# A change to a kernel

A Trainium2 kernel in raw Bass. Each change is traced through the code before it is run; then its result is given, and at the end why.

## The inputs

From the reference program:

~~~python
D_MODEL = 1024
BATCH = 1
SEQ = 512
DEPTH = 2
DEC_BATCH = 1
DEC_SEQ = 64
PAST_LEN = 512
CHUNK = 64
PLE_DIM = 256
HEAD_DIM = 64
NORM_EPS = 1e-6
NEG_BIG = -1e30
TINY = 1e-30
Q_BLOCK = 128
D_FF = 2816
MLA_HEADS = 6
MLA_Q_LORA = 256
MLA_KV_LORA = 128
MLA_NOPE = 64
MLA_ROPE = 32
MLA_V = 64
ROPE_BASE = 10000.0
SWA_HEADS = 6
SWA_KV_HEADS = 2
SWA_WINDOW = 128
SWA_WIN_CHUNKS = SWA_WINDOW // CHUNK
HG_HEADS = 4
HG_KEY = 64
HG_VAL = 64
MLA_IN = MLA_Q_LORA + MLA_KV_LORA + MLA_ROPE
SWA_IN = (SWA_HEADS + 2 * SWA_KV_HEADS) * HEAD_DIM
HG_IN = HG_HEADS * (2 * HG_KEY + 2 * HG_VAL)
D_IN = MLA_IN + SWA_IN + HG_IN
D_MIX = MLA_HEADS * MLA_V + SWA_HEADS * HEAD_DIM + HG_HEADS * HG_VAL
kernel_name = 'hybrid_mla_swa_hgrn2_streaming_step'
_drawn_inputs = setup_inputs
def setup_inputs(seed: int = 0) -> dict:
    key = jax.random.key(seed)
    ks = jax.random.split(key, 40)
    it = iter([ks[j] for j in range(40)])
    nrm = lambda shape, scale: jax.random.normal(next(it), shape, jnp.float32) * scale
    gain = lambda shape: 1.0 + 0.05 * jax.random.normal(next(it), shape, jnp.float32)
    return {
        'x_prompt': nrm((BATCH, SEQ, D_MODEL), 1.0),
        'x_sample': nrm((DEC_BATCH, DEC_SEQ, D_MODEL), 1.0),
        'p_prompt': nrm((DEPTH, BATCH, SEQ, PLE_DIM), 1.0),
        'p_sample': nrm((DEPTH, DEC_BATCH, DEC_SEQ, PLE_DIM), 1.0),
        'cache_mla_ckv': nrm((DEPTH, DEC_BATCH, PAST_LEN, MLA_KV_LORA), 1.0),
        'cache_mla_krope': nrm((DEPTH, DEC_BATCH, PAST_LEN, MLA_ROPE), 1.0),
        'cache_swa_k': nrm((DEPTH, DEC_BATCH, SWA_WINDOW, SWA_KV_HEADS, HEAD_DIM), 1.0),
        'cache_swa_v': nrm((DEPTH, DEC_BATCH, SWA_WINDOW, SWA_KV_HEADS, HEAD_DIM), 1.0),
        'state_hgrn': nrm((DEPTH, DEC_BATCH, HG_HEADS, HG_KEY, HG_VAL), 0.5),
        'ffn1_norm': gain((DEPTH, D_MODEL)),
        'ffn1_up': nrm((DEPTH, D_MODEL, 2 * D_FF), D_MODEL ** -0.5),
        'ffn1_down': nrm((DEPTH, D_FF, D_MODEL), D_FF ** -0.5),
        'mix_norm': gain((DEPTH, D_MODEL)),
        'w_in': nrm((DEPTH, D_MODEL, D_IN), D_MODEL ** -0.5),
        'mla_q_norm': gain((DEPTH, MLA_Q_LORA)),
        'mla_w_uq': nrm((DEPTH, MLA_Q_LORA, MLA_HEADS * (MLA_NOPE + MLA_ROPE)), MLA_Q_LORA ** -0.5),
        'mla_kv_norm': gain((DEPTH, MLA_KV_LORA)),
        'mla_w_ukv': nrm((DEPTH, MLA_KV_LORA, MLA_HEADS * (MLA_NOPE + MLA_V)), MLA_KV_LORA ** -0.5),
        'swa_sinks': nrm((DEPTH, SWA_HEADS), 0.5),
        'hg_lb_logits': nrm((DEPTH, HG_HEADS * HG_KEY), 0.5),
        'hg_out_norm': gain((DEPTH, HG_VAL)),
        'w_out': nrm((DEPTH, D_MIX, D_MODEL), D_MIX ** -0.5),
        'ffn2_norm': gain((DEPTH, D_MODEL)),
        'ffn2_up': nrm((DEPTH, D_MODEL, 2 * D_FF), D_MODEL ** -0.5),
        'ffn2_down': nrm((DEPTH, D_FF, D_MODEL), D_FF ** -0.5),
        'ple_norm': gain((DEPTH, D_MODEL)),
        'ple_gate': nrm((DEPTH, D_MODEL, D_MODEL), D_MODEL ** -0.5),
        'ple_proj': nrm((DEPTH, PLE_DIM, D_MODEL), PLE_DIM ** -0.5),
        'final_norm': gain((D_MODEL,)),
    }
def setup_inputs(seed=0):
    import zlib
    import numpy as np
    out = dict(_drawn_inputs(seed))
    spreads = {}
    factors = {'mla_q_norm': 8.0, 'swa_sinks': 8.0, 'hg_out_norm': 3.408, 'ple_norm': 4.861}
    for name, (base, spread) in spreads.items():
        noise = np.random.default_rng([zlib.crc32(name.encode()), seed]).standard_normal(out[name].shape)
        drawn = base * np.exp(spread * noise) if base else spread * noise
        out[name] = __import__('jax').numpy.asarray(drawn.astype(out[name].dtype))
    for name, factor in factors.items():
        out[name] = (out[name] * factor).astype(out[name].dtype)
    return out
~~~

## The kernel

This version passes the check below. Parts that the changes do not touch are left out, as marked.

~~~python
from contextlib import ExitStack
import numpy as np
import concourse.bass as bass
from concourse import mybir
F32 = mybir.dt.float32
F32R = mybir.dt.float32r
U8 = mybir.dt.uint8
ALU = mybir.AluOpType
ACT = mybir.ActivationFunctionType
AX = mybir.AxisListType
P = 128
DEPTH, D_MODEL, D_FF = 2, 1024, 2816
PROMPT, SAMPLE, PAST = 512, 64, 512
TOK = PROMPT + SAMPLE
HALF = TOK // 2
# ... lines 16 to 20 left out
MLA_SCALE = (NOPE + ROPE) ** -0.5
SWA_SCALE = 64 ** -0.5
# ... lines 23 to 30 left out
W_IN = ("f0", "f1", "q0", "q1", "i0", "i1", "ckv", "kr", "cq0", "cq1", "swk", "swv", "g0", "g1",
        "swq0", "swq1", "swq2", "spare")
BESIDE = {"ckv": ("V0", "V1"), "kr": ("K0", "K1"), "cq0": ("D0", "D1"), "cq1": ("L0", "L1"), "swk": ("L2", "L3"),
          "swv": ("L4", "L5"), "g0": ("L6", "L7"), "g1": ("H0", "L8"), "swq0": ("L9", "L10"),
          "swq1": ("L11", "L12"), "swq2": ("L13", "H1")}
# ... lines 36 to 43 left out
def plan():
    chunks, uses, last_use = {}, {}, []
    def use(name):
        uses[name] = len(uses)
    def chunk(name, *made):
# ... lines 49 to 51 left out
        last_use.append(len(uses) - 1)
# ... lines 53 to 61 left out
    for name in W_IN:
        if name == "spare":
            chunks[name] = len(chunks)
            last_use.append(len(uses) - 1)
# ... lines 66 to 74 left out
        if name == "g0":
            use("swv.turn")
    for m in range(KD):
        chunk(f"out{m}")
    ffn("ffn2")
    for half in range(2):
        chunk(f"proj{half}", *(f"proj{half}.{m}" for m in range(4)))
        for m in range(4):
            chunk(f"gate{4 * half + m}")
            if half == 0 and m == 0:
                use("ple.norm")
    assert len(chunks) % W_SLOTS == 0
    return chunks, uses, last_use
CH, US, LAST = plan()
N_CH = len(CH)
# ... lines 90 to 96 stand in the diff
    pair, v = divmod(u, VARIANTS)
    return ("swa" if pair < 3 else "mla"), pair % 3, v
def unit_keys(u):
    kind, _, v = unit(u)
    if kind == "swa":
        return (128, 256, 256, 256, 192)[v]
    return (128, 256, 384, 512, PAST + SAMPLE)[v]
def unit_tiles(u):
    kind, _, v = unit(u)
    if kind == "swa":
        return ((0,), (0, 1), (1, 2), (2, 3), (4, 5))[v]
    return ((0,), (0, 1), (0, 1, 2), (0, 1, 2, 3), (4, 5, 6, 7, 8))[v]
def opens_mla_pair(u):
    return u < UNITS and u % VARIANTS == 0 and unit(u)[0] == "mla"
# ... lines 111 to 116 stand in the diff
        uses["s", u] = len(uses)
    return uses
X = score_uses()
S_USES = len(X) // 2
assert len(X) % 2 == 0
def out_tile(pair):
    return (pair + 3) % 6
class Event:
    def __init__(self, ctx, nc, name, per, seed=0):
        self.sem = ctx.enter_context(nc.semaphore(name))
        self.per, self.seed = per, seed
    def at(self, layer, count, more=0):
        return layer * self.per + (count + self.seed) + more
def hybrid_step(nc, x_t, p_t, w_all, uq, ukv, par_d, logits_d, cos_sin, ident_d, ones_d, head_ones_d, comb_d,
# ... lines 131 to 133 left out
    with ctx:
# ... lines 135 to 162 left out
        head_ones = place("head_ones", [P, P])
# ... lines 164 to 167 left out
        eps = place("eps", [P, 1])
# ... lines 169 to 197 left out
        tmp = place("tmp", [P, 2, TOK], at=hid_at)
# ... lines 199 to 229 left out
        ps = ctx.enter_context(nc.psum_tensor("ps", [P, 8, 512], F32))
        def slot(u):
            return ps[:, bank(u):bank(u) + 2, 0:HALF]
        def bank(u):
            return 2 * (u % (2 if beside_hgrn(u) else 4))
        def beside_hgrn(u):
            return US["ckv"] <= u <= US["swq2"]
        def hg_bank(name):
            return 4 + 2 * (STEPS.index(name) % 2)
        def hg_flat(name):
            b0 = hg_bank(name)
            return ps[:, b0:b0 + 2, :].rearrange("p a n -> p (a n)")
        def hg_chunks(b0, first, count):
            at = 64 * (first - 4 if first >= 4 else first)
            bank_no = b0 + (1 if first >= 4 else 0)
            return ps[:, bank_no, at:at + 64 * count]
        def blocks64(ap):
            return ap.rearrange("p (c t) -> p c t", t=HG_CHUNK)
        def halves(ap):
            return ap.rearrange("p (a n) -> p a n", a=2)
        def ev(name, per, seed=0):
            return Event(ctx, nc, name, per, seed)
# ... lines 252 to 255 left out
        drained = ev("drained", N_US, 4)
# ... lines 257 to 276 left out
        c_norm = ev("c_norm", 5)
# ... lines 278 to 287 left out
        V_ready = ev("V_ready", 2)
        kd_turned = ev("kd_turned", 2)
        kdT_ready = ev("kdT_ready", 2)
        half_made = ev("half_made", 18)
        dS_made = ev("dS_made", 2)
        S_ready = ev("S_ready", 2 * N_HG)
        lv_diff = ev("lv_diff", 24)
        lv_exp = ev("lv_exp", 12)
        lv_qk = ev("lv_qk", 24)
        A_made = ev("A_made", 14)
        A_taken = ev("A_taken", 14)
# ... lines 299 to 306 stand in the diff
        k_placed = ev("k_placed", 2)
        s_made = [ev(f"s_made{i}", S_USES) for i in range(2)]
        s_free = [ev(f"s_free{i}", 2 * S_USES, 2) for i in range(2)]
        scored = ev("scored", UNITS)
        bound_done = ev("bound_done", UNITS)
        exp_done = ev("exp_done", UNITS // 2)
        recip_done = ev("recip_done", UNITS)
        id_ready = ev("id_ready", UNITS)
        turned = ev("turned", UNITS)
        probT_ready = ev("probT_ready", UNITS)
        pv_done = ev("pv_done", UNITS)
# ... lines 318 to 327 left out
        out_flat = ps[:, 4:6, :].rearrange("p a n -> p (a n)")[:, 0:TOK]
        block = ctx.enter_context(nc.Block())
        def exp_wait(engine, layer, u):
            if unit(u)[0] == "swa":
                engine.wait_ge(exp_done.sem, exp_done.at(layer, u + 1))
            else:
                slot_wait(engine, layer, X["s", u])
        def slot_wait(engine, layer, x):
            engine.wait_ge(s_free[x % 2].sem, s_free[x % 2].at(layer, 2 * (x // 2 + 1)))
        def made_wait(engine, layer, x):
            engine.wait_ge(s_made[x % 2].sem, s_made[x % 2].at(layer, x // 2 + 1))
        def s_pair(x):
            return ps[:, 2 * (x % 2):2 * (x % 2) + 2, :]
        def s_flat(x):
            return s_pair(x).rearrange("p a n -> p (a n)")
        def by_itself(engine):
            engine.sem_inc(passed.sem, 1)
# ... lines 345 to 348 left out
        def _(sp):
# ... lines 350 to 356 left out
            with sp.Fori(0, DEPTH) as L:
# ... lines 358 to 368 left out
                sp.wait_ge(made.sem, made.at(L, US["swq2"] + 1))
# ... lines 370 to 374 left out
                sp.wait_ge(c_norm.sem, c_norm.at(L, 5))
# ... lines 376 to 378 left out
                sp.wait_ge(drained.sem, drained.at(L, US["swq2"] + 1))
# ... lines 380 to 388 left out
                by_itself(sp)
# ... lines 390 to 399 left out
        def _(act):
            act.dma_start(h[:, :, :], x_t).then_inc(x_in.sem, 16)
            act.dma_start(par[:, :], par_d[DEPTH]).then_inc(x_in.sem, 16)
            for dst, src in ((cs[:, :], cos_sin), (ident[:, :], ident_d), (ones[:, :], ones_d),
                             (head_ones[:, :], head_ones_d), (comb[:, :, :], comb_d), (dist[:, :], dist_d),
# ... lines 405 to 415 left out
            def root(layer, use, scale, out, k):
                act.wait_ge(made.sem, made.at(layer, US[use] + 1))
                act.activation(halves(out), slot(US[use]), ACT.Sqrt, bias=eps[:, 0:1], scale=scale) \
# ... lines 419 to 429 left out
            def ffn(L, f):
                for g, pairs in enumerate(FF_GROUPS):
                    c0, u0 = CH[f"{f}.{g}.up0"], US[f"{f}.{g}.up0"]
                    j0 = hid_before(f, g)
                    def two_pairs(i, c, u, tile, first):
                        for pr in range(2):
# ... lines 436 to 440 left out
                            act.wait_ge(drained.sem, drained.at(L, ug + 1, i * 4))
# ... lines 442 to 460 left out
                    for m in range(KD):
                        step(L, d0 + m)
                        act.wait_ge(drained.sem, drained.at(L, v0 + m + 1))
# ... lines 464 to 466 left out
            def mixer_inputs(L):
                for name in W_IN:
# ... lines 469 to 471 left out
                    if name == "q0":
                        act.wait_ge(drained.sem, drained.at(L, US["f1"] + 1))
                        act.activation(fx[:, :, :], fx[:, :, :], ACT.Exp, scale=-1.0).then_inc(f_exp.sem, 1)
                    if name == "i0":
                        act.wait_ge(drained.sem, drained.at(L, US["q1"] + 1))
# ... lines 477 to 492 left out
                    if name == "swq0":
                        head_out(L, 0)
                        act.wait_ge(drained.sem, drained.at(L, US["g1"] + 1))
# ... lines 496 to 498 left out
                    if name == "swv":
                        act.wait_ge(c_norm.sem, c_norm.at(L, 2))
# ... lines 501 to 505 left out
                act.wait_ge(O_out.sem, O_out.at(L, 4))
                act.activation(tmp[:, 0:2, :], hk[:, :, :], ACT.Square).then_inc(O_sq.sem, 1)
# ... lines 508 to 522 left out
            def head_out(L, j):
# ... lines 524 to 527 left out
                ins.then_inc(O_out.sem, 2)
            def project(L, pr):
                act_k, act_n, act_e, act_c, act_v = (X[i, pr] for i in "KNECV")
                values = mv[pr % 2]
                made_wait(act, L, act_k)
                act.activation(kT[0:64, 1, 0:1024], s_flat(act_k)[64:P, :], ACT.Copy) \
                   .then_inc(s_free[act_k % 2].sem, 1)
                made_wait(act, L, act_n)
                act.activation(halves(qT[0:64, 1, :]), s_pair(act_n)[64:P, :, 0:HALF], ACT.Copy) \
                   .then_inc(s_free[act_n % 2].sem, 1)
                made_wait(act, L, act_e)
                for a in range(2):
                    act.activation(kT[0:64, a, 1024:], s_pair(act_e)[64 * a:64 * a + 64, 0, 0:64], ACT.Copy)
                act.activation(values[0:64, 8, :], s_pair(act_e)[0:64, 1, 0:P], ACT.Copy) \
                   .then_inc(s_free[act_e % 2].sem, 2)
                made_wait(act, L, act_c)
                act.activation(halves(qT[64:96, 1, :]), s_pair(act_c)[96:P, :, 0:HALF], ACT.Copy) \
                   .then_inc(s_free[act_c % 2].sem, 1)
                made_wait(act, L, act_v)
                act.activation(values[:, 0:8, :].rearrange("p (a t) v -> p a (t v)", a=2), s_pair(act_v), ACT.Copy) \
                   .then_inc(s_free[act_v % 2].sem, 2)
            def softmax_exp(L, u):
                kind, pr, v = unit(u)
                b, x, nk = u % 2, X["s", u], unit_keys(u)
# ... lines 552 to 555 left out
                for a in range(1 if v == 4 else 2):
                    if kind == "swa":
                        ins = act.activation(prob[:, b, a, 0:nk + 1], score[:, b, a, 0:nk + 1], ACT.Exp,
                                             bias=stat[:, b, 2 + a:3 + a], scale=SWA_SCALE,
# ... lines 560 to 562 left out
                    elif v < 4:
                        act.activation(prob[:, b, a, 0:nk], s_pair(x)[:, a, 0:nk], ACT.Exp,
                                       bias=stat[:, b, 2 + a:3 + a], scale=MLA_SCALE,
                                       accum_out=stat[:, b, 4 + a:5 + a]).then_inc(s_free[x % 2].sem, 1)
                    else:
                        act.activation(flat[:, 0:nk], s_flat(x)[:, 0:nk], ACT.Exp, bias=stat[:, b, 2:3],
                                       scale=MLA_SCALE, accum_out=stat[:, b, 4:5]).then_inc(s_free[x % 2].sem, 2)
            def copy_t(L, u):
# ... lines 571 to 574 left out
                if v == 4:
                    act.activation(probT[0:64, u % 2, 1, 0:P], ps[0:64, 7, 0:P], ACT.Copy)
                    act.activation(probT[:, u % 2, 0, 0:P * (n - 1)], ps[:, 6, 0:P * (n - 1)], ACT.Copy) \
                       .then_inc(probT_ready.sem, 1)
                else:
                    act.activation(probT[:, u % 2, :, 0:P * n], ps[:, 6:8, 0:P * n], ACT.Copy) \
                       .then_inc(probT_ready.sem, 1)
            def outputs(L, pair):
                act.wait_ge(pv_done.sem, pv_done.at(L, VARIANTS * (pair + 1)))
                if pair == 3:
                    act.wait_ge(O_norm.sem, O_norm.at(L, 3))
                act.activation(hid_hi[:, out_tile(pair), :], out_flat, ACT.Copy).then_inc(att_hi.sem, 1)
# ... lines 587 to 596 stand in the diff
                    if u and u % VARIANTS == 0:
# ... lines 598 to 603 stand in the diff
                        softmax_exp(L, u + 3)
                    if u == HEAD_HI:
                        act.wait_ge(O_norm.sem, O_norm.at(L, 4))
                        act.activation(hid_hi[:, 6:8, :], hk[:, :, :], ACT.Copy).then_inc(O_hi.sem, 1)
                outputs(L, PAIRS - 1)
            with act.Fori(0, DEPTH) as L:
                ffn(L, "ffn1")
                mixer_inputs(L)
                attention(L)
                for m in range(KD):
                    step(L, CH[f"out{m}"])
                    act.wait_ge(drained.sem, drained.at(L, US[f"out{m}"] + 1))
# ... lines 616 to 618 left out
                for half in range(2):
                    step(L, CH[f"proj{half}"])
                    for m in range(4 * half, 4 * half + 4):
# ... lines 622 to 624 left out
                        act.wait_ge(drained.sem, drained.at(L, US[f"gate{m}"] + 1))
# ... lines 626 to 631 left out
            act.activation(halves(r[:, :]), slot(0), ACT.Sqrt, bias=eps[:, 0:1]).then_inc(root_done.sem, 1)
        @block.vector
        def _(dve):
            dve.memset(eps[:, :], EPS).then_inc(drained.sem, 4)
# ... lines 636 to 644 left out
            def inverse(layer, use, roots, out, early=None):
                dve.wait_ge(root_done.sem, root_done.at(layer, roots))
                if early is None:
                    dve.reciprocal(out, out).then_inc(drained.sem, 1)
                    dve.wait_ge(drained.sem, drained.at(layer, US[use] + 1))
# ... lines 650 to 652 left out
            def scaled(layer, u, out, more=0):
                dve.wait_ge(made.sem, made.at(layer, u + 1, more * 4))
                return dve.tensor_tensor(out, slot(u), halves(r[:, :]), ALU.mult)
# ... lines 656 to 683 left out
            def ffn(L, f):
                roots = 1 if f == "ffn1" else 5
                for g, pairs in enumerate(FF_GROUPS):
                    c0, u0 = CH[f"{f}.{g}.up0"], US[f"{f}.{g}.up0"]
                    j0 = hid_before(f, g)
                    def two_pairs(i, c, u, tile, first):
                        for pr in range(2):
# ... lines 691 to 695 left out
                            scaled(L, ug, halves(gate[:, pr, :]), i).then_inc(drained.sem, 1)
                            if not (first and pr == 0):
                                step(L, c + 2 * pr + 1, i)
                            scaled(L, ug + 1, halves(val[:, pr, :]), i) \
                                .then_inc(drained.sem, 2 if first and pr == 0 else 1)
                            j = j0 + tile + pr
                            dve.wait_ge(drained.sem, drained.at(L, ug + 2, i * 4))
# ... lines 703 to 717 left out
                    def down(m, q, i):
                        dve.wait_ge(made.sem, made.at(L, v0 + q + 1, i * 4))
                        dve.scalar_tensor_tensor(halves(h[:, m, :]), slot(v0 + q), 0.5, halves(h[:, m, :]),
                                                 ALU.mult, ALU.add).then_inc(drained.sem, 1)
# ... lines 722 to 768 left out
            def mixer_inputs(L):
                for name in W_IN:
# ... lines 771 to 789 left out
                    if name == "f1":
                        inverse(L, "mix.norm", 2, r[:, :], 2)
                        for j in range(2):
                            scaled(L, US[f"f{j}"], halves(fx[:, j, :])).then_inc(drained.sem, 1 + j)
                        continue
                    u = US[name]
                    if name[0] in "qgi":
                        dst = {"q": hq, "g": hg, "i": vT}[name[0]][:, int(name[1]), :]
                        scaled(L, u, halves(dst)).then_inc(drained.sem, 1)
                        if name == "g0":
                            turned_values(L)
                    elif name == "swv":
                        scaled(L, u, halves(swvT[:, :])).then_inc(drained.sem, 1)
                    elif name == "ckv":
                        to_parts(L, u, ckv, PROMPT + PAST)
                    elif name == "kr":
                        scaled(L, u, halves(kr[:, :])).then_inc(drained.sem, 1)
                        dve.wait_ge(drained.sem, drained.at(L, u + 1))
                        dve.tensor_tensor(kr[:, :], kr[:, :], cs[:, :], ALU.mult).then_inc(c_raw.sem, 1)
                    elif name in ("cq0", "cq1"):
                        scaled(L, u, halves(cq[:, int(name[2]), :])).then_inc(drained.sem, 1)
                    elif name == "swk":
                        inverse(L, "ckv.norm", 3, c_root[:, :])
                        for lo, hi, to in ((0, PROMPT, 0), (PROMPT, TOK, PROMPT + PAST)):
                            dve.scalar_tensor_tensor(ckv[:, to:to + hi - lo], ckv[:, to:to + hi - lo],
                                                     par[:, PAR["kv_norm"]:PAR["kv_norm"] + 1],
                                                     c_root[:, lo:hi], ALU.mult, ALU.mult).then_inc(c_norm.sem, 1)
                        to_parts(L, u, swk, PROMPT + 128)
                        dve.wait_ge(made.sem, made.at(L, US["kr.sum"] + 1))
                        dve.tensor_copy(halves(krs[64:96, :]),
                                        ps[64:96, bank(US["kr.sum"]):bank(US["kr.sum"]) + 2, 0:HALF]) \
                           .then_inc(drained.sem, 1)
                        inverse(L, "cq.norm", 4, c_root[:, :])
                        for j in range(2):
                            dve.scalar_tensor_tensor(cq[:, j, :], cq[:, j, :],
                                                     par[:, PAR["q_norm"] + j:PAR["q_norm"] + j + 1],
                                                     c_root[:, :], ALU.mult, ALU.mult).then_inc(c_norm.sem, 1)
                    else:
                        scaled(L, u, halves(swq[:, int(name[3]), :])).then_inc(drained.sem, 1)
                dve.tensor_scalar(sink8[:, :], par[:, PAR["sink"]:PAR["sink"] + 6], 1 / SWA_SCALE, None, ALU.mult) \
                   .then_inc(c_norm.sem, 1)
                take(L, 2 * LEVELS - 1)
            def to_parts(L, u, dst, sample_at):
                dve.wait_ge(made.sem, made.at(L, u + 1))
                dve.tensor_tensor(dst[:, 0:HALF], ps[:, bank(u), 0:HALF], r[:, 0:HALF], ALU.mult)
                dve.tensor_tensor(dst[:, HALF:PROMPT], ps[:, bank(u) + 1, 0:PROMPT - HALF],
                                  r[:, HALF:PROMPT], ALU.mult)
                dve.tensor_tensor(dst[:, sample_at:sample_at + SAMPLE], ps[:, bank(u) + 1, PROMPT - HALF:HALF],
                                  r[:, PROMPT:], ALU.mult).then_inc(drained.sem, 1)
            def turned_values(L):
                u = US["swv.turn"]
                dve.wait_ge(made.sem, made.at(L, u + 1))
                dve.tensor_copy(swv[:, 0:4, :], ps[:, bank(u), :].rearrange("p (b k) -> p b k", b=4))
                dve.tensor_copy(swv[0:64, 5, :], ps[0:64, bank(u) + 1, 0:P]).then_inc(drained.sem, 1)
# ... lines 844 to 891 left out
            def take(L, n):
                j, lv = divmod(n, LEVELS)
                dve.wait_ge(A_made.sem, A_made.at(L, n + 1))
                b0 = hg_bank(f"L{n}")
                if lv:
                    dve.wait_ge(A_taken.sem, A_taken.at(L, n))
                    by_itself(dve)
                for first, count in ((0, 4), (4, 5)):
                    src, dst = blocks64(hg_chunks(b0, first, count)), A[:, j, first:first + count, :]
                    if lv == 0:
                        ins = dve.tensor_tensor(dst, src, diag[:, :].unsqueeze(1).to_broadcast([P, count, HG_CHUNK]),
                                                ALU.mult)
                    else:
                        ins = dve.copy_predicated(dst, mask[:, lv - 1, :].unsqueeze(1)
                                                  .to_broadcast([P, count, HG_CHUNK]), src)
                ins.then_inc(A_taken.sem, 1)
            def head_norm(L, u):
# ... lines 909 to 915 stand in the diff
                    dve.scalar_tensor_tensor(flat(hk[:, :, :]), flat(hk[:, :, :]),
                                             par[:, PAR["hg_out"]:PAR["hg_out"] + 1], flat(tmp[:, :, :]),
                                             ALU.mult, ALU.mult).then_inc(O_norm.sem, 1)
                if u == HEAD_NORM[3]:
                    dve.wait_ge(O_norm.sem, O_norm.at(L, 3))
                    dve.tensor_tensor(hk[:, :, :], hk[:, :, :], hg[:, :, :], ALU.mult).then_inc(O_norm.sem, 1)
                if u == HEAD_HI + 1:
                    dve.wait_ge(O_hi.sem, O_hi.at(L, 1))
                    dve.tensor_tensor(hid_lo[:, 6:8, :], hk[:, :, :], hid_hi[:, 6:8, :].bitcast(F32),
                                      ALU.subtract).then_inc(O_lo.sem, 1)
            def project(L, pr):
                rot, dve_k, dve_n, dve_c = (X[i, pr] for i in "RKNC")
                made_wait(dve, L, rot)
                dve.tensor_tensor(halves(tq[:, :]), s_pair(rot)[:, :, 0:HALF], halves(cs[:, :]), ALU.mult) \
                   .then_inc(s_free[rot % 2].sem, 2)
                made_wait(dve, L, dve_k)
                dve.tensor_copy(kT[0:64, 0, 0:1024], s_flat(dve_k)[0:64, :]).then_inc(s_free[dve_k % 2].sem, 1)
                made_wait(dve, L, dve_n)
                dve.tensor_copy(halves(qT[0:64, 0, :]), s_pair(dve_n)[0:64, :, 0:HALF]) \
                   .then_inc(s_free[dve_n % 2].sem, 1)
                made_wait(dve, L, dve_c)
                dve.tensor_copy(halves(qT[64:96, 0, :]), s_pair(dve_c)[64:96, :, 0:HALF]) \
                   .then_inc(s_free[dve_c % 2].sem, 1)
            def bound(L, u):
                kind, pr, v = unit(u)
                b, x, nk = u % 2, X["s", u], unit_keys(u)
                made_wait(dve, L, x)
                if kind == "swa":
                    for a in range(2):
# ... lines 945 to 955 left out
                        dve.scalar_tensor_tensor(score[rows, b, at, 0:nk], dist[rows, k0:k0 + nk],
                                                 -slope / SWA_SCALE, s_pair(x)[rows, a, 0:nk],
                                                 ALU.mult, ALU.add).then_inc(s_free[x % 2].sem, 1)
                    slot_wait(dve, L, x)
# ... lines 960 to 962 left out
                else:
                    n, src = 2, s_pair(x)[:, :, 0:nk]
                dve.reduce_max(stat[:, b, 0:n], src, AX.X).then_inc(scored.sem, 1)
# ... lines 966 to 968 left out
            def invert(L, u):
                b, n = u % 2, 1 if unit(u)[2] == 4 else 2
                exp_wait(dve, L, u)
                dve.reciprocal(stat[:, b, 6:6 + n], stat[:, b, 4:4 + n]).then_inc(recip_done.sem, 1)
                if u >= 2:
                    dve.wait_ge(turned.sem, turned.at(L, u - 1))
                dve.wait_ge(recip_done.sem, recip_done.at(L, u + 1))
                dve.tensor_tensor(scaled_id[:, b, 0:n, :], ident[:, :].unsqueeze(1).to_broadcast([P, n, P]),
                                  stat[:, b, 6:6 + n].unsqueeze(2).to_broadcast([P, n, P]), ALU.mult) \
                   .then_inc(id_ready.sem, 1)
            def outputs(L, pair):
                dve.wait_ge(att_hi.sem, att_hi.at(L, pair + 1))
# ... lines 981 to 986 stand in the diff
                invert(L, 1)
                bound(L, 2)
                for u in range(UNITS):
                    if u and u % VARIANTS == 0:
# ... lines 991 to 1000 stand in the diff
                ffn(L, "ffn1")
                mixer_inputs(L)
                attention(L)
                for m in range(KD):
                    step(L, CH[f"out{m}"])
                    u = US[f"out{m}"]
                    dve.wait_ge(made.sem, made.at(L, u + 1))
                    dve.tensor_tensor(halves(h[:, m, :]), slot(u), halves(h[:, m, :]), ALU.add) \
                       .then_inc(drained.sem, 1)
                    if m:
# ... lines 1011 to 1016 left out
                for half in range(2):
                    step(L, CH[f"proj{half}"])
                    for m in range(4):
                        u = US[f"proj{half}.{m}"]
                        dve.wait_ge(made.sem, made.at(L, u + 1))
                        dve.tensor_copy(halves(pp[:, m, :]), slot(u)).then_inc(drained.sem, 1)
                    for m in range(4 * half, 4 * half + 4):
# ... lines 1024 to 1028 left out
                        scaled(L, u, halves(gate[:, m % 2, :])).then_inc(drained.sem, 1 + last)
# ... lines 1030 to 1044 left out
        def _(pool):
# ... lines 1046 to 1062 left out
            with pool.Fori(0, DEPTH) as L:
                squares(L, 0, lambda t: pool.wait_ge(drained.sem, drained.at(L, US[f"ffn1.2.down{t}"] + 1)),
                        "ffn1.norm")
                pool.wait_ge(made.sem, made.at(L, US["mix.norm"] + 1))
                pool.wait_ge(drained.sem, drained.at(L, US["ckv"] + 1))
# ... lines 1068 to 1070 left out
                for j, dst in enumerate((sq, cq1_sq)):
                    pool.wait_ge(drained.sem, drained.at(L, US[f"cq{j}"] + 1))
                    pool.tensor_tensor(dst[:, :], cq[:, j, :], cq[:, j, :], ALU.mult).then_inc(c_sq.sem, 1)
                pool.wait_ge(drained.sem, drained.at(L, US["swq2"] + 1))
                by_itself(pool)
# ... lines 1076 to 1079 left out
                squares(L, 1, lambda t: pool.wait_ge(drained.sem, drained.at(L, US[f"out{t}"] + 1)), "cq.norm")
                squares(L, 2, lambda t: pool.wait_ge(drained.sem, drained.at(L, US[f"ffn2.2.down{t}"] + 1)),
# ... lines 1082 to 1084 left out
        def _(pe):
            pe.sem_inc(made.sem, made.seed)
            for parity in range(2):
                pe.sem_inc(s_free[parity].sem, 2)
# ... lines 1089 to 1091 left out
            def free(layer, u, more=0):
                slots = 2 if beside_hgrn(u) else 4
                pe.wait_ge(drained.sem, drained.at(layer, u + 1 - slots, more * 4))
            def dense(n, u, src_hi, src_lo, kts, w_at=lambda k: k * P, wait=None):
                s = n % W_SLOTS
                for k in kts:
# ... lines 1098 to 1100 left out
                    for i, (w, m) in enumerate(((wh, src_hi), (wh, src_lo), (wl, src_hi))):
                        for c in range(2):
                            ins = pe.matmul(ps[:, bank(u) + c, 0:HALF], w, m[:, k, c * HALF:(c + 1) * HALF],
                                            start=(k == kts[0] and i == 0), stop=(k == kts[-1] and i == 2))
                return ins
            def norm(layer, use, acc_count):
# ... lines 1107 to 1109 left out
                for c in range(2):
                    ins = pe.matmul(ps[:, bank(u) + c, 0:HALF], ones[:, :], acc[:, c * HALF:(c + 1) * HALF],
# ... lines 1112 to 1144 left out
            def mixer_inputs(L):
                for name in W_IN:
# ... lines 1147 to 1158 left out
                    if name == "swk":
# ... lines 1160 to 1162 left out
                        for c in range(2):
                            ins = pe.matmul(ps[0:96, bank(u) + c, 0:HALF], comb[0:64, 0, 0:96],
                                            kr[0:64, c * HALF:(c + 1) * HALF], start=True, stop=True)
                        ins.then_inc(made.sem, 1)
                        small_sum(L, "cq.norm", [sq[:, :], cq1_sq[:, :]], ones[:, :], c_sq.at(L, 4))
                    if name == "g0":
                        u = US["swv.turn"]
                        free(L, u)
                        pe.wait_ge(drained.sem, drained.at(L, US["swv"] + 1))
                        by_itself(pe)
# ... lines 1173 to 1175 left out
            def turn_blocks(src, b0):
                for b, (t0, tn) in enumerate(BLOCKS):
                    ins = pe.transpose(ps[0:tn, b0 + b // 4, P * (b % 4):P * (b % 4) + P], src[:, t0:t0 + tn],
                                       ident[:, :])
                return ins
            def small_sum(L, use, srcs, lhs, count):
# ... lines 1182 to 1184 left out
                for i, src in enumerate(srcs):
                    for c in range(2):
                        ins = pe.matmul(ps[:, bank(u) + c, 0:HALF], lhs, src[:, c * HALF:(c + 1) * HALF],
                                        start=(i == 0), stop=(i == len(srcs) - 1))
                ins.then_inc(made.sem, 1)
            def hgrn(L, name):
                kind, n = name[0], int(name[1:])
                b0 = hg_bank(name)
                if kind == "V":
                    pe.wait_ge(drained.sem, drained.at(L, US["i1"] + 1))
                    by_itself(pe)
                    turn_blocks(vT[:, n, :], b0).then_inc(V_turned.sem, 1)
                if kind == "K":
                    pe.wait_ge(V_ready.sem, V_ready.at(L, n + 1))
                    pe.wait_ge(kd_ready.sem, kd_ready.at(L, 1))
                    turn_blocks(kd[:, n, :], b0).then_inc(kd_turned.sem, 1)
                if kind == "D":
                    pe.wait_ge(kdT_ready.sem, kdT_ready.at(L, n + 1))
                    by_itself(pe)
# ... lines 1204 to 1209 stand in the diff
                    by_half(L, 9 * n + 8, lambda a, rows, c: heads(n, b0, rows, c)).then_inc(O_made.sem, 1)
            def by_half(L, at, half):
                for step_no in range(2):
                    parts = [range(0, 4), range(4, N_HG)]
                    if step_no:
                        parts.reverse()
                        pe.wait_ge(half_made.sem, half_made.at(L, half_count(at)))
                        by_itself(pe)
                    for i in range(5):
                        for a in range(2):
# ... lines 1220 to 1228 left out
            def hg_out(b0, rows, c):
                return hg_chunks(b0, c, 1)[rows, :]
            def state_parts(j, b0, rows, c):
                return pe.matmul(hg_out(b0, rows, c), kdT[rows, j, c, :], V[rows, j, c, :], start=True, stop=True)
            def level(L, n, b0):
# ... lines 1234 to 1241 left out
                elif n == LEVELS + 2:
                    pe.wait_ge(O_out.sem, O_out.at(L, 2))
                else:
                    pe.wait_ge(A_taken.sem, A_taken.at(L, n if n == LEVELS + 1 else n - 1))
                by_itself(pe)
                def half(a, rows, c):
                    t = slice(64 * c, 64 * c + 64)
                    return pe.matmul(hg_out(b0, rows, c), k[rows, t], q[rows, t], start=True, stop=True)
                by_half(L, 9 * j + 1 + lv, half).then_inc(A_made.sem, 1)
            def heads(j, b0, rows, c):
                out = hg_out(b0, rows, c)
                ins = pe.matmul(out, V[rows, j, c, :], A[rows, j, c, :], start=True, stop=(c == 0))
                if c:
                    state = S[rows, j, c - 1 if c < N_HG - 1 else S_SAMPLE, :]
                    ins = pe.matmul(out, state, qG[rows, j, 64 * c:64 * c + 64], start=False, stop=True)
                return ins
# ... lines 1258 to 1267 stand in the diff
            def project(L, pr):
                if pr == 0:
                    pe.wait_ge(k_placed.sem, k_placed.at(L, 2))
                    pe.wait_ge(late_in.sem, late_in.at(L, late_in.per))
                wk, wv = ukv_w[:, pr, 0:P], ukv_w[:, pr, P:2 * P]
                def query(x, cols):
                    b0 = take_slot(L, x)
                    for k in range(2):
                        for c in range(2):
                            ins = pe.matmul(ps[:, b0 + c, 0:HALF], uq_w[:, k, pr, cols],
                                            cq[:, k, c * HALF:(c + 1) * HALF], start=(k == 0), stop=(k == 1))
                    ins.then_inc(s_made[x % 2].sem, 1)
                query(X["R", pr], slice(0, P))
                x = X["K", pr]
                b0 = take_slot(L, x)
                for c in range(2):
                    ins = pe.matmul(ps[:, b0 + c, :], wk, ckv[:, 512 * c:512 * c + 512], start=True, stop=True)
                ins.then_inc(s_made[x % 2].sem, 1)
                query(X["N", pr], slice(P, 2 * P))
                x = X["E", pr]
                b0 = take_slot(L, x)
                pe.matmul(ps[:, b0, 0:64], wk, ckv[:, 1024:], start=True, stop=True)
                pe.matmul(ps[0:64, b0 + 1, 0:P], ckv[:, 1024:], wv, start=True, stop=True) \
                    .then_inc(s_made[x % 2].sem, 1)
                x = X["C", pr]
                b0 = take_slot(L, x)
                for c in range(2):
                    ins = pe.matmul(ps[:, b0 + c, 0:HALF], comb[:, 1, :], tq[:, c * HALF:(c + 1) * HALF],
                                    start=True, stop=True)
                ins.then_inc(s_made[x % 2].sem, 1)
                x = X["V", pr]
                b0 = take_slot(L, x)
                for t in range(8):
                    ins = pe.matmul(ps[:, b0 + t // 4, 128 * (t % 4):128 * (t % 4) + 128],
                                    ckv[:, 128 * t:128 * t + 128], wv, start=True, stop=True)
                ins.then_inc(s_made[x % 2].sem, 1)
            def scores(L, u):
                kind, pr, v = unit(u)
                x, nk = X["s", u], unit_keys(u)
                t0, nq = BLOCKS[v]
                b0 = take_slot(L, x)
                by_itself(pe)
                for a in range(2):
                    if kind == "swa":
                        rows = slice(64 * a, 64 * a + 64)
                        k0 = (0, 0, 128, 256, 512)[v]
                        q, keys = swq[rows, pr, t0:t0 + nq], swk[rows, k0:k0 + nk]
                        to = slice(64 * a, 64 * a + 64) if v == 4 else slice(0, P)
                        ins = pe.matmul(ps[to, b0 + a, 0:nk], q, keys, start=True, stop=True)
                        continue
                    q = qT[0:100, a, t0:t0 + nq]
                    if v < 4:
                        ins = pe.matmul(ps[:, b0 + a, 0:nk], q, kT[0:100, a, 0:nk], start=True, stop=True)
                        continue
                    to = slice(64 * a, 64 * a + 64)
                    pe.matmul(ps[to, b0, 0:512], q, kT[0:100, a, PROMPT:PROMPT + 512], start=True, stop=True)
                    ins = pe.matmul(ps[to, b0 + 1, 0:nk - 512], q, kT[0:100, a, PROMPT + 512:PROMPT + nk],
                                    start=True, stop=True)
                ins.then_inc(s_made[x % 2].sem, 1)
# ... lines 1327 to 1332 stand in the diff
                flat = prob[:, u % 2, :, :].rearrange("p a n -> p (a n)")
                for i in range(len(tiles)):
                    if v == 4:
                        last = i == len(tiles) - 1
                        kn = 64 if last else P
                        to = ps[0:64, 7, 0:P] if last else ps[:, 6, P * i:P * i + P]
                        ins = pe.matmul(to, flat[:, P * i:P * i + kn], scaled_id[:, u % 2, 0, :], start=True, stop=True)
                        continue
                    for a in range(2):
                        ins = pe.matmul(ps[:, 6 + a, P * i:P * i + P], prob[:, u % 2, a, P * i:P * i + P],
                                        scaled_id[:, u % 2, a, :], start=True, stop=True)
                ins.then_inc(turned.sem, 1)
            def weigh(L, u):
# ... lines 1346 to 1349 left out
                by_itself(pe)
                tiles = unit_tiles(u)
                for i, t in enumerate(tiles):
                    last = i == len(tiles) - 1
                    kn = 64 if v == 4 and last else P
                    for a in range(2):
                        rows = slice(64 * a, 64 * a + 64)
                        values = (swv if kind == "swa" else mv[pr % 2])[0:kn, t, rows]
                        if v == 4:
                            src = probT[0:kn, u % 2, 1 if last else 0, (0 if last else P * i) + 64 * a:
                                        (0 if last else P * i) + 64 * a + 64]
                            to = ps[rows, 5, 0:64]
                        else:
                            src, to = probT[:, u % 2, a, P * i:P * i + P], ps[rows, 4, P * v:P * v + P]
# ... lines 1364 to 1385 stand in the diff
                ffn(L, "ffn1")
                mixer_inputs(L)
                attention(L)
                mixed = (3, 4, 5, 6, 7, 0, 1, 2)
                assert US["out0"] % 4 != 2
                def split(k):
                    if k == mixed[0]:
                        pe.wait_ge(att_lo.sem, att_lo.at(L, PAIRS - 1))
                        pe.wait_ge(O_lo.sem, O_lo.at(L, 1))
                    if k == mixed[-1]:
                        pe.wait_ge(att_lo.sem, att_lo.at(L, PAIRS))
# ... lines 1397 to 1417 left out
            pe.wait_ge(drained.sem, DEPTH * N_US + 1)
            for c in range(2):
                ins = pe.matmul(ps[:, c, 0:HALF], ones[:, :], acc[:, c * HALF:(c + 1) * HALF],
# ... lines 1421 to 1468 left out
def _constants():
# ... lines 1470 to 1479 left out
    head_ones = np.kron(np.eye(2), np.full((64, 64), 1 / 64)).astype(np.float32)
# ... lines 1481 to 1494 left out
    return dict(cos_sin=cos_sin, ident_d=np.eye(P, dtype=np.float32),
                ones_d=np.full((P, P), 1 / D_MODEL, np.float32), head_ones_d=head_ones, comb_d=comb,
# ... lines 1497 to 1558 left out
~~~

## The check

Each version is built for the chip and then run in the instruction-level simulator with its race detector on. The run must end, and the outputs must be finite and agree with the reference within bounds. A version can fail by a data race, a semaphore race, a deadlock, NaN or inf, wrong values, a read of memory that it has not written, or a refusal by the build. The simulator fills memory that was never written with NaN and refuses most reads of bytes that still belong to an earlier tile. The race detector takes semaphore waits and drains, with what follows from them, as order. Queue order serves between TensorE's matmuls and transposes, except in the row-tile case below; on another engine it does not order a compute instruction's write after an earlier compute instruction's read, whatever the distance. It also counts as data races, when nothing orders them, two engines on one PSUM bank and 32-partition quadrant, reads included; two matmuls from different row tiles of one tiling mode into one bank and quadrant; and two Pool instructions in which different Q7 cores both read or both write the same 16 partitions, the cores being counted from each operand's start partition. A wait on an engine's compute instruction covers its earlier compute instructions. Most reads of SBUF or PSUM bytes last written under another tensor's name are refused, padding included.

## Change 1, to the kernel above

~~~diff
--- before.py
+++ after.py
@@ -90,7 +90,7 @@
 PAD_US = -len(US) % 4
 N_US = len(US) + PAD_US
 PAIRS, VARIANTS = 6, 5
-HEAD_NORM, HEAD_HI = (15, 16, 18, 19), 21
+MEAN_SQUARES, HEAD_NORM, HEAD_HI = 8, (15, 16, 18, 19), 21
 UNITS = PAIRS * VARIANTS
 PIECES = ("R", "K", "N", "E", "C", "V")
 def unit(u):
@@ -111,6 +111,9 @@
 def score_uses():
     uses = {}
     for u in range(UNITS):
+        if u == MEAN_SQUARES + 3:
+            for j in range(2):
+                uses["M", j] = len(uses)
         if opens_mla_pair(u):
             for piece in PIECES:
                 uses[piece, unit(u)[1]] = len(uses)
@@ -299,8 +302,6 @@
         O_made = ev("O_made", 2)
         O_out = ev("O_out", 4)
         O_sq = ev("O_sq", 1)
-        O_ms = ev("O_ms", 1)
-        O_root = ev("O_root", 2)
         O_norm = ev("O_norm", 4)
         O_hi = ev("O_hi", 1)
         O_lo = ev("O_lo", 1)
@@ -587,10 +588,6 @@
             def attention(L):
                 softmax_exp(L, 0)
                 softmax_exp(L, 1)
-                act.wait_ge(O_ms.sem, O_ms.at(L, 1))
-                for j in range(2):
-                    act.activation(halves(tmp[:, j, :]), ps[:, 4 + 2 * j:6 + 2 * j, 0:HALF], ACT.Sqrt,
-                                   bias=eps[:, 0:1]).then_inc(O_root.sem, 1)
                 copy_t(L, 0)
                 softmax_exp(L, 2)
                 for u in range(UNITS):
@@ -598,6 +595,12 @@
                         outputs(L, u // VARIANTS - 1)
                     if u + 1 < UNITS:
                         copy_t(L, u + 1)
+                    if u == MEAN_SQUARES:
+                        for j in range(2):
+                            x = X["M", j]
+                            made_wait(act, L, x)
+                            act.activation(halves(tmp[:, j, :]), s_pair(x)[:, :, 0:HALF], ACT.Sqrt,
+                                           bias=eps[:, 0:1]).then_inc(s_free[x % 2].sem, 2)
                     if opens_mla_pair(u + 3):
                         project(L, unit(u + 3)[1])
                     if u + 3 < UNITS:
@@ -909,7 +912,7 @@
                 flat = lambda t: t.rearrange("p a n -> p (a n)")
                 if u in HEAD_NORM[0:2]:
                     j = HEAD_NORM.index(u)
-                    dve.wait_ge(O_root.sem, O_root.at(L, j + 1))
+                    slot_wait(dve, L, X["M", j])
                     dve.reciprocal(tmp[:, j, :], tmp[:, j, :]).then_inc(O_norm.sem, 1)
                 if u == HEAD_NORM[2]:
                     dve.wait_ge(O_norm.sem, O_norm.at(L, 2))
@@ -981,6 +984,7 @@
                 dve.tensor_tensor(hid_lo[:, out_tile(pair), :], out_flat,
                                   hid_hi[:, out_tile(pair), :].bitcast(F32), ALU.subtract).then_inc(att_lo.sem, 1)
             def attention(L):
+                dve.wait_ge(c_norm.sem, c_norm.at(L, 5))
                 bound(L, 0)
                 bound(L, 1)
                 invert(L, 0)
@@ -991,10 +995,10 @@
                         outputs(L, u // VARIANTS - 1)
                     if opens_mla_pair(u + 3):
                         project(L, unit(u + 3)[1])
+                    if u + 2 < UNITS:
+                        invert(L, u + 2)
                     if u + 3 < UNITS:
                         bound(L, u + 3)
-                    if u + 2 < UNITS:
-                        invert(L, u + 2)
                     head_norm(L, u)
                 outputs(L, PAIRS - 1)
             with dve.Fori(0, DEPTH) as L:
@@ -1204,6 +1208,11 @@
                     by_half(L, 9 * n, lambda a, rows, c: state_parts(n, b0, rows, c)).then_inc(dS_made.sem, 1)
                 if kind == "L":
                     level(L, n, b0)
+                if name == "H1":
+                    pe.wait_ge(drained.sem, drained.at(L, US["swq2"] + 1))
+                    by_itself(pe)
+                    scores(L, 0)
+                    scores(L, 1)
                 if kind == "H":
                     pe.wait_ge(A_taken.sem, A_taken.at(L, LEVELS * (n + 1)))
                     by_itself(pe)
@@ -1258,10 +1267,12 @@
             def mean_squares(L):
                 pe.wait_ge(O_sq.sem, O_sq.at(L, 1))
                 for j in range(2):
+                    x = X["M", j]
+                    b0 = take_slot(L, x)
                     for c in range(2):
-                        ins = pe.matmul(ps[:, 4 + 2 * j + c, 0:HALF], head_ones[:, :],
+                        ins = pe.matmul(ps[:, b0 + c, 0:HALF], head_ones[:, :],
                                         tmp[:, j, c * HALF:(c + 1) * HALF], start=True, stop=True)
-                ins.then_inc(O_ms.sem, 1)
+                    ins.then_inc(s_made[x % 2].sem, 1)
             def take_slot(L, x):
                 pe.wait_ge(s_free[x % 2].sem, s_free[x % 2].at(L, 2 * (x // 2)))
                 return 2 * (x % 2)
@@ -1327,6 +1338,8 @@
             def turn(L, u):
                 v, tiles = unit(u)[2], unit_tiles(u)
                 pe.wait_ge(id_ready.sem, id_ready.at(L, u + 1))
+                if u == 0:
+                    pe.wait_ge(O_out.sem, O_out.at(L, 4))
                 if u:
                     pe.wait_ge(probT_ready.sem, probT_ready.at(L, u))
                 by_itself(pe)
@@ -1364,22 +1377,20 @@
                         ins = pe.matmul(to, values, src, start=(i == 0), stop=last)
                 ins.then_inc(pv_done.sem, 1)
             def attention(L):
-                pe.wait_ge(drained.sem, drained.at(L, US["swq2"] + 1))
-                by_itself(pe)
-                scores(L, 0)
-                scores(L, 1)
-                mean_squares(L)
-                pe.wait_ge(O_root.sem, O_root.at(L, 2))
-                by_itself(pe)
+                scores(L, 2)
                 turn(L, 0)
-                scores(L, 2)
                 for u in range(UNITS):
-                    if u + 1 < UNITS:
+                    opens = opens_mla_pair(u + 3)
+                    if opens and u + 1 < UNITS:
                         turn(L, u + 1)
-                    if opens_mla_pair(u + 3):
+                    if u == MEAN_SQUARES:
+                        mean_squares(L)
+                    if opens:
                         project(L, unit(u + 3)[1])
                     if u + 3 < UNITS:
                         scores(L, u + 3)
+                    if not opens and u + 1 < UNITS:
+                        turn(L, u + 1)
                     weigh(L, u)
             pe.wait_ge(const_in.sem, 16 * 9)
             with pe.Fori(0, DEPTH) as L:
~~~

### Trace

1. The diff, in order.
   - Constants: adds `MEAN_SQUARES` = 8.
   - `score_uses`: adds uses M0 and M1 before unit 11, in the score slots (banks 0-1 and 2-3, `s_made`/`s_free`).
   - Events: removes `O_ms` and `O_root`.
   - ACT `attention`: removes the early Sqrt from banks 4-7. Adds it at u = 8, after `copy_t(L, u + 1)`, reading `s_pair(x)`, writing `tmp`, and adding 2 to `s_free`.
   - `head_norm`: waits on M's slot.
   - DVE `attention`: waits for `c_norm` 5, and `invert(u + 2)` moves before `bound(u + 3)`.
   - PE `hgrn`: `scores(0)` and `scores(1)` move ahead of H1's matmuls.
   - `mean_squares`: writes a slot through `take_slot`, with one `s_made` increment per j.
   - `turn`: unit 0 waits `O_out` 4.
   - PE `attention`: `turn(u + 1)` moves after `scores(u + 3)` unless an MLA pair opens; `mean_squares` runs at u = 8.

2. Numbering. Units 0 to 10 take x = 0 to 10. At u = 11, `uses["M", j]` gives M0 = 11 and M1 = 12, then s11 = 13, s12 = 14, s13 = 15, s14 = 16, R0 = 17. The total is 30 + 18 + 2 = 50, so `S_USES` = 25 and the parity assertion holds. Each parity has 25 uses, `s_made` per layer is 25 and `s_free` per layer is 50. Every use frees 2, M included (`then_inc(s_free[x % 2].sem, 2)`). The layer totals agree.

3. Do the early scores wait for something that H1 itself must release? H1 first waits `drained.at(L, US["swq2"] + 1)`, then `A_taken` 14 if LEVELS is 7 (L13 is the last level, and DVE ends with `take(L, 2 * LEVELS - 1)`). On DVE, the swq2 `scaled` stands inside the name loop, ahead of that last `take`. The old wait for the last `A_taken` therefore already needed swq2 drained. The new wait adds no cycle. The scores write banks 0-3, while `hg_bank` gives banks 4-7.

4. Does `bound(0)` now start before `sink8` is written? Formerly the scores followed H1's `A_taken` wait, which covered `sink8`. Now `dve.wait_ge(c_norm.sem, c_norm.at(L, 5))` covers it: 2 for ckv, 2 for cq and 1 for `sink8` make 5. This closes. Whether `score` shares bytes with a buffer H1 reads is settled in placement lines that are left out.

5. Banks 4-7 at the start of attention. `turn(0)` writes banks 6-7 and `weigh(0)` bank 4. ACT reads H1's result in `head_out`, which adds 2 to `O_out`; the new wait for 4 precedes `turn(0)`. L13's bank was released by the `A_taken` wait in H1. The PSUM page of the Trainium skill has two engines colliding per bank and quadrant, and these waits keep ACT and DVE out.

6. `tmp`. PE reads `tmp[:, j, ...]` for M j, and ACT overwrites that same j only after `made_wait` on x = 11 or 12, which follows those matmuls. DVE takes the reciprocal at u = 15 after `slot_wait` on M0: count 2·(11//2 + 1) = 12 on parity 1. Uses 1, 3, 5, 7, 9 give 10, and M0 gives the last 2. This closes, provided ACT reaches the Sqrt.

7. First trip of the reordered loops. PE issues scores(2), turn(0), then at u = 0 scores(3), turn(1), weigh(0). scores(3) takes x = 3 and needs `s_free[1]` count 2, which `bound(1)` gives in the DVE preamble. turn(1) needs `id_ready` 2, from `invert(1)`, also in the preamble. It also needs `probT_ready` 1, from `copy_t(0)`, which follows turn(0). ACT at u = 0 does copy_t(1), then exp(3). DVE does invert(2), needing exp(2) and turn(0), then bound(3). The trip runs through.

8. An ordinary middle trip, u = 7. PE scores(10) takes x = 10 and needs `s_free[0]` count 10, from x = 0, 2, 4, 6, 8. `bound(8)` gave the last of these in DVE trip 5. Then turn(8) needs `invert(8)` (DVE trip 6) and `copy_t(7)` (ACT trip 6). ACT does copy_t(8), then exp(10). No cycle: an SWA slot is freed by DVE inside `bound`, and never waits for a later ACT copy.

9. Trip u = 8, the one with M. `opens_mla_pair(11)` is false since 11 % 5 = 1, so PE's order is mean_squares, scores(11), turn(9), weigh(8).
   - M0, x = 11: `take_slot` needs `s_free[1]` count 10; uses 1, 3, 5, 7, 9 give it through `bound(9)`.
   - M1, x = 12: needs `s_free[0]` count 12; uses 0, 2, 4, 6, 8, 10 give it through `bound(10)` in DVE trip 7.
   - scores(11), x = 13: needs `s_free[1]` count 2·6 = 12. Only 10 exist without M0, so ACT's Sqrt of M0 must come first.

10. Can ACT reach that Sqrt? Its trip 8 reads `copy_t(L, u + 1)`, which is `copy_t(9)`, and only then `if u == MEAN_SQUARES:`. `copy_t(9)` reads `ps[:, 6:8, 0:P * n]`, the transposes of unit 9, which turn(9) writes.
    - The opening lines of `copy_t` are left out, but its data exists only after `ins.then_inc(turned.sem, 1)` of turn(9), and the passing version must hold it for that.
    - Could turn(9) have been issued earlier? PE trip 7 issues turn(u + 1) = turn(8), and trip 8 places turn(9) in `if not opens and u + 1 < UNITS`, after `scores(L, u + 3)`.

11. The ring is closed. PE stands in `take_slot` for scores(11), waiting for M0's two frees. ACT stands before `copy_t(9)`, waiting for turn(9). turn(9) is behind scores(11) on PE. Could another engine supply the two frees? M is read by ACT alone; DVE's `bound(11)` uses x = 13 and needs scores(11) first. DVE trip 8 does invert(10), whose `turned` wait is met by turn(8), then blocks in `bound(11)`. Nothing breaks the ring, in the first layer and on every schedule.

12. Remaining places. At trips that open a pair (u = 12, 17, 22), PE keeps turn(u + 1) ahead of `project`, and ACT does copy_t(u + 1) before `project`, so those orders agree. The M trip is the only one where a slot is needed back from ACT while turn(u + 1) is still unissued and `opens` is false, apart from MLA units. For an MLA unit such as scores(18) at u = 15, x − 2 is s16, freed by exp(16) in ACT trip 13, which is earlier, so it is met. In the last trips (u = 27 to 29) no scores are issued and turn(u + 1) runs alone.

13. Weighing. Slot counts, `sink8`, bank reuse and `tmp` order hold in the printed lines; the possible sharing of `score` with an HGRN buffer is not visible. The fault met with certainty is the three-way wait at u = 8: scores(11) on M0's release, that release behind `copy_t(9)`, and `copy_t(9)` on turn(9) behind scores(11). The forecast is a deadlock.

Verdict before the run: it deadlocks (chance of passing: 3 in 100).

### Result

The version deadlocked.

~~~text
DeadlockException: Deadlock detected!
simulate(): machine quiescent with 8 timeline(s) still parked — deadlock:
  Core 0: ACT waits for PE, PE waits for ACT.
  The program has branches, so an instruction said to be still to come may never run.
  Core 0: ACT is stuck at I-1229 (EventSemaphore, just before kernel.py:577): turned (Sem164) is 9 and must be >= 10. PE I-8596 (Matmult, kernel.py:1355) adds 1 on each pass of its loop, and PE is stuck in that loop at I-8764; 29 more instructions would add to it.
  Core 0: PE is stuck at I-8764 (EventSemaphore, just before kernel.py:1327): s_free1 (Sem158) is 12 and must be >= 14. ACT I-1237 (Activation, kernel.py:602) would add 2, but comes 6 instructions after I-1229, where ACT is stuck; 42 more instructions would add to it.
  Core 0: DVE is stuck at I-3606 (TensorCopy, kernel.py:957): s_made1 (Sem156) is 6 and must be >= 7. PE I-8538 (Matmult, kernel.py:1327) adds 1 on each pass of its loop, and PE is stuck in that loop at I-8764; 24 more instructions would add to it.
  Core 0: PL is stuck at I-5026 (RegisterAlu, just before kernel.py:1052): drained (Sem105) is 95 and must be >= 96. DVE I-2236 (TensorTensor, kernel.py:658) adds 1 on each pass of its loop, and DVE is stuck in that loop at I-3606; 108 more instructions would add to it.
  Core 0: SP is stuck at I-12133 (FusedRegOps, just before kernel.py:356): wlo_ready (Sem103) is 91 and must be >= 92. DVE I-2215 (TensorTensor, kernel.py:644) add
~~~

## Trying a fix

Step 11 has the ring. ACT stands before `copy_t(9)` with `turned` 9 of 10. PE stands in `take_slot` for `scores(11)` with `s_free1` at 12 of 14, the seed of 2 included; M0's Sqrt would add the missing 2. That Sqrt must come ahead of `copy_t`.

~~~diff
--- before.py
+++ after.py
@@ -594,6 +594,4 @@
                     if u and u % VARIANTS == 0:
                         outputs(L, u // VARIANTS - 1)
-                    if u + 1 < UNITS:
-                        copy_t(L, u + 1)
                     if u == MEAN_SQUARES:
                         for j in range(2):
@@ -602,4 +600,6 @@
                             act.activation(halves(tmp[:, j, :]), s_pair(x)[:, :, 0:HALF], ACT.Sqrt,
                                            bias=eps[:, 0:1]).then_inc(s_free[x % 2].sem, 2)
+                    if u + 1 < UNITS:
+                        copy_t(L, u + 1)
                     if opens_mla_pair(u + 3):
                         project(L, unit(u + 3)[1])
~~~

ACT's Sqrt now needs only M0 and M1, whose slots `bound(9)` and `bound(10)` free before DVE trip 8. It frees `scores(11)`, then turn(9) and `copy_t(9)` follow in the same order as on PE. No count changes. The opening trips already agree. The remaining risk is a race the deadlock hid. Passing is more likely than not. Chance of passing: 77 in 100.

The patched version passed the check.

The run confirms that freeing M0's slot ahead of `copy_t(9)` lets the trip through, and that no race behind the deadlock fails the check; the patched version was not run on a chip. The patch cures the fault and keeps every line of the change, with no wait added. It puts `copy_t(9)` after M's two `Sqrt` activations. With PE's order as it is, `copy_t(9)` has to follow the one of M0 in any case, so only its place after the one of M1 is extra. Another place to mend is PE's order, with `turn(9)` ahead of `scores(11)`.

## Why change 1 failed

The deciding rule is in the code: each engine's program passes a wait before its later instructions, so a slot's release must not stand behind work that the taking engine issues only after it asks for that slot again. In the kernel before the change, `turn(L, u + 1)` stood first in every trip that issues one, and the `Sqrt` used no score slot. A chip would hang too, as the hang page of the Trainium skill lists unsatisfiable semaphore waits; not run.

The trace in hindsight. Steps 9 to 11 decided it, and `bound(11)` as DVE's stop is borne out too.

Step 10 quotes the wrong branch. Unit 9 is pair 1 with v = 4, so `copy_t(9)` reads `ps[0:64, 7, 0:P]` and `ps[:, 6, 0:P * (n - 1)]`, not `ps[:, 6:8, 0:P * n]`; turn(9) writes these too, so the ring is the same. Step 12 is wrong that the M trip is the only such one: at u = 9 `opens` is false, and `scores(12)`, x = 14, needs M1's slot back from ACT before turn(10) is issued. In the failing version that release stands behind `copy_t(9)`, not `copy_t(10)`, so it is met once trip 8 gets through. Also, at u = 29 no `turn` is issued, since `u + 1 < UNITS` fails.

Steps 3, 4, 5 and 10 leaned on left-out lines: the value of `LEVELS`, where `score` lies, the body of `head_out`, and the opening of `copy_t`. The message settles the last by showing ACT waiting on `turned`. The patched version keeps the early scores and the `c_norm` wait, so the doubt over `score` sharing bytes does not fail the check.

To carry over. When a use is inserted into a ring of two slots and one engine's order is changed in the same edit, list for that trip what the releasing engine waits for before its release, and check that the taking engine issues it before it asks for the slot again.
